# A change to a kernel

A Trainium2 kernel in Tile. Each change is traced through the code before it is run; then its result is given, and at the end why.

## The inputs

From the reference program:

~~~python
D_MODEL = 1024
BATCH = 1
SEQ = 256
DEPTH = 2
N_EVEN = (DEPTH + 1) // 2
N_ODD = DEPTH // 2
GROUP_WIDTH = D_MODEL // 2
RET_HEADS = 4
RET_HEAD_DIM = GROUP_WIDTH // RET_HEADS
RET_W = RET_HEADS * RET_HEAD_DIM
RET_THETA = 10000.0
DIFF_HEADS = 4
DIFF_HEAD_DIM = GROUP_WIDTH // (2 * DIFF_HEADS)
DIFF_V_DIM = 2 * DIFF_HEAD_DIM
DIFF_QK_W = 2 * DIFF_HEADS * DIFF_HEAD_DIM
DIFF_V_W = DIFF_HEADS * DIFF_V_DIM
ROPE_THETA = 500000.0
DIFF_ROT_DIM = DIFF_HEAD_DIM // 4
MLA_HEADS = 4
MLA_Q_RANK = 256
MLA_KV_RANK = 128
MLA_NOPE = 64
MLA_ROPE = 32
MLA_V = GROUP_WIDTH // MLA_HEADS
GLA_HEADS = 4
GLA_K_DIM = GROUP_WIDTH // 2 // GLA_HEADS
GLA_V_DIM = GROUP_WIDTH // GLA_HEADS
GLA_K_W = GLA_HEADS * GLA_K_DIM
GLA_V_W = GLA_HEADS * GLA_V_DIM
GLA_GATE_RANK = 16
GLA_TAU = 16.0
CHUNK = 64
Q_BLOCK = 128
N_GROUPS = 4
EXPERTS_PER_GROUP = 8
N_EXPERTS = N_GROUPS * EXPERTS_PER_GROUP
TOP_K_IN_GROUP = 2
D_EXPERT = 512
MOE_BLOCK = 128
ALPHA = (2.0 * DEPTH) ** 0.25
def setup_inputs(seed=0):
    out = dict(first_inputs(seed))
    for name, value in second_inputs(seed + 1).items():
        if name != "x":
            out[name + "_2"] = value
    return out
def setup_inputs(seed=0):
    import zlib
    import numpy as np
    out = dict(_drawn_inputs(seed))
    spreads = {}
    factors = {'ev_lk1': 6.237,
     'ev_lq2': 6.317,
     'ev_lk2': 2.933,
     'ev_subln': 8.0,
     'od_q_norm': 8.0,
     'od_w_uq': 3.669,
     'od_kv_norm': 8.0,
     'od_gla_w2_f': 4.565,
     'od_gla_w2_b': 4.024,
     'od_gla_norm': 8.0,
     'moe_b_grp': 8.0,
     'moe_b_exp': 8.0,
     'pool_scale_2': 8.0,
     'hgrn_norm_g_2': 8.0}
    for name, (base, spread) in spreads.items():
        noise = np.random.default_rng([zlib.crc32(name.encode()), seed]).standard_normal(out[name].shape)
        drawn = base * np.exp(spread * noise) if base else spread * noise
        out[name] = __import__('jax').numpy.asarray(drawn.astype(out[name].dtype))
    for name, factor in factors.items():
        out[name] = (out[name] * factor).astype(out[name].dtype)
    return out
~~~

## The kernel

This version passes the check below. Parts that the changes do not touch are left out, as marked.

~~~python
import math
from contextlib import ExitStack, contextmanager
import numpy as np
import concourse.bass as bass
import concourse.tile as tile
from concourse import mybir
F32 = mybir.dt.float32
F32R = mybir.dt.float32r
I32 = mybir.dt.int32
U32 = mybir.dt.uint32
AF = mybir.ActivationFunctionType
ALU = mybir.AluOpType
# ... lines 13 to 15 left out
P = 128
T = 256
D = 1024
KC = D // P
# ... lines 20 to 24 left out
EPS_RMS = 1e-6
# ... lines 26 to 28 left out
class Net:
    def __init__(self, tc, es, A, ring=6):
# ... lines 31 to 35 left out
        self.sb = pool("sb", 2)
# ... lines 37 to 45 left out
        self.turn, self.slots = 0, []
        self.pairs, self.late, self.ep = 0, [], None
    def constants(self):
# ... lines 49 to 51 left out
        self.zero = s[:, P + 1:].to_broadcast([P, P])
        nc.gpsimd.memset(s[:, P:P + 1].bitcast(F32), 1.0)
        self.sums = s[:, P:P + 1].to_broadcast([P, P]), s[:, :P]
        self.any = s[:, :P].unsqueeze(1).to_broadcast([P, 4, P])
# ... lines 56 to 70 left out
    def phase(self, slots=""):
        with ExitStack() as es:
            pool = lambda name, bufs: es.enter_context(self.tc.tile_pool(name=self.nm(name), bufs=bufs, reuse_waits="tile"))
            self.turn, self.slots = 0, []
            pools = lambda: (pool("p1", 1), pool("pb", 2), pool("p2", 1))
            if slots:
                more = pool("ring2", max(slots.count("m"), 1))
                xs, ms = ["xl", "xh"], [f"m{i}" for i in range(9)][::-1]
                self.slots = [{"r": (self.ring, "w"), "m": (more, "w"), "w": (self.wk, "wl"), "e": (self.ep, "e"), "h": (None, "h"), "n": (None, "n"), "f": (None, "f")}.get(c) or ((more, ms.pop()) if c == "o" else (self.sb, xs.pop())) for c in slots]
            self.p1, self.pb, self.p2 = pools()
            yield
        self.turn, self.slots = 0, []
    def nm(self, s):
        self.n += 1
        return f"{s}_{self.n}"
    def load(self, src):
        slots = self.slots or [(self.ring, "w")]
        pool, tag = slots[self.turn % len(slots)]
        self.turn += 1
# ... lines 90 to 122 left out
    def split(self, src, n=2048, late=False):
# ... lines 124 to 126 left out
        def part(eng, a, b):
            c = slice(a, b)
            r.append(eng.tensor_tensor(lo[:, c], src[:, c], hi[:, c].bitcast(F32), ALU.subtract))
        r = [nc.scalar.copy(hi[:, :n], src[:, :n])]
        if late:
            self.late += [lambda: part(nc.gpsimd, 0, n // 2), lambda: part(nc.vector, n // 2, n)]
        else:
            part(nc.vector, 0, n)
# ... lines 135 to 139 left out
    def finish(self, n):
        for _ in range(n):
# ... lines 142 to 153 left out
    def take(self, late=False):
        w = self.ready.pop(0)
        if not self.ready:
            self.prepare(late)
        return w
    def mm3(self, out, a, b, start, stop, **k):
        mm = self.nc.tensor.matmul
        mm(out, a[0], b[0], start=start, stop=False, **k)
        mm(out, a[0], b[1], start=False, stop=False, **k)
        mm(out, a[1], b[0], start=False, stop=stop, **k)
# ... lines 164 to 170 left out
    def new_xT(self):
        self.x2 = self.sb.tile([P, KC, 2, T], F32R, tag="x2", name=self.nm("x2"), bufs=1)
        return [self.x2[:, :, i] for i in range(2)]
    def x_halves(self):
        self.new_xT()
        t = self.x2.rearrange("p k i t -> p (k i t)").bitcast(F32)
# ... lines 177 to 186 left out
    def load_gain(self, i, eng=None):
        gain = [self.new_xf().rearrange("p a b -> p (a b)") for _ in range(2)]
# ... lines 189 to 197 left out
    def turned(self, out, src, j):
        self.nc.tensor.matmul(out, src, self.ident, is_transpose=True, start=j == 0, stop=False, skip_group_check=True)
# ... lines 200 to 203 left out
    def keep_busy(self, bank, n, any=None):
        bank = bank.rearrange("p a b -> p (a b)") if len(bank.shape) == 3 else bank
        for _ in range(n):
            self.nc.tensor.matmul(bank, self.zero, self.any if any is None else any, start=True, stop=True)
    def new_xf(self):
        return self.sb.tile([P, 4, P], F32, tag="xf", name=self.nm("xf"), bufs=4)
    def norm(self, acc, ln, parts, out=None, plan=None, order=QUARTERS, first=None, idle=0):
        nc, sm = self.nc, self.sm
        V, S, G = nc.vector, nc.scalar, nc.gpsimd
        z = [self.sb.tile([P, 2, 512], F32, tag="n", name=self.nm("n")) for _ in range(2)]
        gain, offset = ln if out is not None else (ln, self.offset[1])
        tile = lambda sh, name: sm.tile([P] + sh, F32, tag=name, name=self.nm(name))
        st, mv = ([tile(sh, n) for _ in range(2)] for sh, n in (([2, 6], "bn"), ([2], "mv")))
        rs = {}
        xf = [[None] * 2 for _ in range(2)]
# ... lines 219 to 231 left out
        def busy(blk, h, n):
            pts[blk, h] = self.bank([4, P])
            self.keep_busy(pts[blk, h], n)
        def turn(blk, h):
            if (blk, h) not in pts:
                pts[blk, h] = self.bank([4, P])
            for j in range(4):
                self.turned(pts[blk, h][:, j], z[blk][:, h, j * P:(j + 1) * P], j)
            nc.tensor.matmul(pts[blk, h], offset, self.pick[:, 4 * h:4 * h + 4].unsqueeze(2).to_broadcast([P, 4, P]),
                             start=False, stop=True, skip_group_check=True)
# ... lines 242 to 249 left out
        with self.tc.manual_schedule():
# ... lines 251 to 283 left out
            turn(0, 0)
            scaled(0, 1)
            turn(0, 1)
            if plan:
# ... lines 288 to 290 left out
                plan(xf, turn, whole)
# ... lines 292 to 306 left out
            turn(1, 0)
            turn(1, 1)
# ... lines 309 to 321 left out
    def ffn(self, pre, ln_i, out=None):
        with self.phase():
            nc = self.nc
            self.pairs = 1
            o0 = [t[:, 0:T].rearrange("p (g f) -> p g f", g=2) for t in self.pair()]
# ... lines 327 to 330 left out
            xf, (xh, _) = pre(first=first)
            x2 = self.x2
            self.take()
# ... lines 334 to 336 left out
            def do_down(c, hh, hl, pieces):
                if c % 2 == 0 and c not in down:
                    down[c] = self.take()
                dh, dl = down[c - c % 2]
                for blk, h in pieces:
                    s = slice((c % 2) * D + h * 512, (c % 2) * D + h * 512 + 512)
                    bs = slice(blk * P, (blk + 1) * P)
                    self.mm3(acc[blk][h], (hh[:, bs], hl[:, bs]), (dh[:, s], dl[:, s]), False, c == NFC - 1, skip_group_check=True)
# ... lines 345 to 347 left out
            def summed(h, bank):
                nc.vector.tensor_reduce(h, bank.rearrange("p i t -> p t i"), AX.X, ALU.add)
# ... lines 350 to 357 left out
            pair = lambda: [self.pb.tile([P, T], F32, tag=t, name=self.nm(t)) for t in ("sl", "h")]
            sl0, h0 = pair()
            for blk in range(2):
                bs = slice(blk * P, (blk + 1) * P)
# ... lines 362 to 364 left out
            for c in range(1, NFC):
                wh, wl = self.take()
                if c == NFC - 1:
                    down[NFC - KEPT] = self.take()
                sl, h = pair()
                for g, t in enumerate((sl, h)):
                    ps = self.ps.tile([P, 2, T], F32, tag="ps", name=self.nm("gu"))
                    for k in range(KC):
                        s = slice((g * KC + k) * P, (g * KC + k + 1) * P)
                        nc.tensor.matmul(ps, wh[:, s], x2[:, k], start=k == 0, stop=False, skip_group_check=True)
                        nc.tensor.matmul(ps[:, 0], wl[:, s], xh[:, k], start=False, stop=k == KC - 1, skip_group_check=True)
# ... lines 376 to 378 left out
                    if c == 1 and g == 0:
                        pt = self.bank([T])
# ... lines 381 to 389 left out
            down[NFC - 2] = self.take()
# ... lines 391 to 409 left out
    def router(self, w):
# ... lines 411 to 416 left out
        def logits(xf, blk, h):
            if blk == h == 0:
                bank = self.acc.tile([P, 512], F32, tag="a00", name=self.nm("pl"))
                b["pl"] = bank[:, 0:80].rearrange("p (b e) -> p b e", b=2)
                b["pr"] = bank[:, 80:176].rearrange("p (b e) -> p b e", b=3)
# ... lines 422 to 484 left out
    def turn_x(self, xf, blk, h):
        pt = self.bank([512])
# ... lines 487 to 489 left out
    def gather_mm(self, pg, S, xr, q, start, stop):
        per = pg.shape[1]
        for j in range(per):
            for i, v in enumerate(xr):
                for b in range(2):
                    self.nc.tensor.matmul(pg[:, j], v[:, b, q * per + j], S[:, b], start=start and j + i + b == 0,
                                          stop=stop and i == len(xr) - 1 and b == 1, skip_group_check=True)
# ... lines 497 to 503 left out
    def gather(self, S, n, xr, xg, q, s=0):
        pg = self.bank([512 // n, n])
        self.gather_mm(pg, S, xr, q, True, True)
        self.gather_out(pg[:, :, s:], xg[:, :, s:], q)
    def slot_map(self, S, gcol, h=None):
# ... lines 509 to 516 left out
        for i in range(n):
            ST = self.pb.tile([P, 2, P], F32R, tag="ST", name=self.nm("ST"), bufs=3)
            gs = self.pb.tile([P, 1], F32, tag="gs", name=self.nm("gs"), bufs=3)
            for o in range(n):
                src, dst = (slice(64 * k, 64 * k + 64) if n == 2 else slice(0, P) for k in (i, o))
# ... lines 522 to 527 left out
    def expert_in(self, pu, i, xg, ws):
        for half, w in enumerate(ws):
# ... lines 530 to 547 left out
    def expert_down(self, hT, wd, gs, plain=False):
        nc = self.nc
        py = self.ps.tile([P, 512], F32, tag="ps", name=self.nm("py"))
        for j, w in enumerate(wd):
# ... lines 552 to 561 left out
        for jj in range(2):
            r, o = (slice(64 * i, 64 * i + 64) for i in (jj, 1 - jj))
# ... lines 564 to 568 left out
    def combine(self, acc, ST, ys, which=QUARTERS):
        for b, j in which:
            self.nc.tensor.matmul(acc[b][j], ST[:, b], ys[j], start=False, stop=False, skip_group_check=True)
    def combine_last(self, acc, ST, y, b):
        for i, v in enumerate(y):
            for j in range(2):
                r = slice(64 * j, 64 * j + 64)
                self.nc.tensor.matmul(acc[b][j], ST[r, b], v[r], start=False, stop=i == 1, skip_group_check=True)
    def quarters(self, t):
        return [t[:, 512 * q:512 * q + 512] for q in range(4)]
    def load_tiles(self, src, tiles):
        n = len(tiles)
        for i, t in enumerate(tiles):
# ... lines 582 to 591 left out
    def parted_tiles(self, tag):
        if tag == "h":
            return [self.wk.tile([P, 2048], F32R, tag="wh", name=self.nm("w")).bitcast(F32)]
        if tag == "n":
            return [self.sb.tile([P, 2, 512], F32, tag="n", name=self.nm("w")).rearrange("p a b -> p (a b)") for _ in range(2)]
        return [self.new_xf().rearrange("p a b -> p (a b)") for _ in range(4)]
# ... lines 598 to 618 left out
    def _moe(self, pre, wg, wu, wd, ln_i):
# ... lines 620 to 623 left out
        self.turn = len(loaded)
        first = stream[0]
        del stream[:1 + self.turn]
        def fetch(n):
            for _ in range(min(n, len(stream))):
                if len(stream) <= 6 * (E - 9):
                    self.turn += next(i for i in range(len(self.slots)) if self.slots[(self.turn + i) % len(self.slots)][0])
                pool, tag = self.slots[self.turn % len(self.slots)]
                if pool:
                    loaded.append(self.quarters(self.load(stream.pop(0))))
                else:
                    self.turn += 1
                    loaded.append(self.load_tiles(stream.pop(0), self.parted_tiles(tag)))
        w = self.routes
        fetch(len(self.slots) - 3 - self.turn)
# ... lines 639 to 649 left out
        xr = [self.wk.tile([P, 2, KC, P], F32R, tag="wl", name=self.nm("xr")) for _ in range(2)]
        AC, V = nc.scalar, nc.vector
        b0 = {}
        def plan(xf, turn, whole):
            half = lambda t, h: t[:, :, 64 * h:64 * h + 64]
            def raw(blk, h):
                if h == 0:
                    x0.append(self.sb.tile([P, 2, 512], F32, tag="n", name=self.nm("x0")).rearrange("p a b -> p (a b)").rearrange("p (k f) -> p k f", k=KC))
# ... lines 658 to 663 left out
            for h in range(2):
                whole(0, h)
                logits(xf, 0, h)
                turn(1, h)
# ... lines 668 to 689 left out
            for g in range(2):
                pg = self.bank([4, 64])
                for k in range(4):
                    for b in range(2):
                        nc.tensor.matmul(pg[:, k], x0[b][:, 4 * g + k], S0[:, b], start=k + b == 0, stop=b == 1, skip_group_check=True)
# ... lines 695 to 701 left out
        def overflow():
            total = nc.values_load(nbi[0:1, 32:33], min_val=0, max_val=96)
            with tc.If(total > 0):
                ov = [self.sb.tile([P, 2, 512], F32, tag="n", name=self.nm("ov")) for _ in range(2)]
# ... lines 706 to 708 left out
                with tc.For_i(0, E, 1) as e:
                    n_e = nc.values_load(nbi[0:1, bass.ds(e, 1)], min_val=0, max_val=3)
                    with tc.For_i(0, n_e, 1) as b:
# ... lines 712 to 730 left out
                        pu = self.bank([2, 256])
                        for i, v in enumerate((vg, vu)):
# ... lines 733 to 735 left out
                        for i in range(2):
                            for j in range(2):
                                po = self.bank([512])
                                nc.tensor.matmul(po, ST[:, i], y[j], start=True, stop=True)
                                nc.vector.tensor_tensor(ov[i][:, j], ov[i][:, j], po, ALU.add)
                for i in range(2):
                    for j in range(2):
                        nc.tensor.matmul(acc[i][j], self.ident, ov[i][:, j], start=False, stop=False, skip_group_check=True)
# ... lines 744 to 749 left out
        for e in range(E):
            fetch(6 - len(loaded))
            ws = [loaded.pop(0) for _ in range(6)]
# ... lines 753 to 760 left out
            with tc.manual_schedule(engines={PE}):
                pu = self.bank([2, 256])
# ... lines 763 to 795 left out
    def pair(self):
        self.pairs = 1 - self.pairs
        return [self.acc.tile([P, 512], F32, tag=f"a{self.pairs}{h}", name=self.nm("pr")) for h in range(2)]
    def granule_tok(self, x, k0, outs, first, last, blks=(0, 1), w=None, **k):
        n = outs[0].shape[-1]
        wh, wl = w or self.take()
        for blk in blks:
            bs = slice(blk * P, (blk + 1) * P)
            for j in range(4):
                s = slice(j * n, (j + 1) * n)
                self.mm3(outs[blk], (x[0][:, k0 + j, bs], x[1][:, k0 + j, bs]), (wh[:, s], wl[:, s]),
                         first and j == 0, last and j == 3, **k)
    def granule_feat(self, x, k0, outs, first, last):
        wh, wl = self.take()
        for c in range(4):
            for j in range(4):
                s = slice(j * 512 + c * P, j * 512 + c * P + P)
                self.mm3(outs[c // 2][:, c % 2], (wh[:, s], wl[:, s]), (x[0][:, k0 + j], x[1][:, k0 + j]),
                         first and j == 0 and c % 2 == 0, last and j == 3, skip_group_check=True)
    def first_slab(self, pre, n=512, whole=False):
        self.pairs = 1
        o = [t[:, :n] for t in self.pair()]
# ... lines 818 to 823 left out
        for _ in range(1 + whole):
            self.take()
        return xf, x, o
    def rest_slab(self, x, o):
        self.granule_tok(x, 4, o, False, True)
    def slab(self, x, between=(), n=512, feat=False):
        o = [t[:, :n] for t in self.pair()]
        if feat:
            o = [t.rearrange("p (c t) -> p c t", c=2) for t in o]
        f = self.granule_feat if feat else self.granule_tok
        f(x, 0, o, True, False)
        for g in between:
            g()
        f(x, 4, o, False, True)
        return o
    def out_proj(self, mT, ks, acc, ends=None, late=True, both=False):
        skip = dict(skip_group_check=True)
        o = lambda h: [acc[0][h], acc[1][h]]
        if both:
            v = self.take()
            zero = lambda b: self.granule_tok(mT, 4 * ks, o(0), False, not ends, (b,), v, **skip)
        else:
            self.granule_tok(mT, 4 * ks, o(0), False, not ends, **skip)
        w = self.take(late and not ends)
        one = lambda b: self.granule_tok(mT, 4 * ks, o(1), False, not ends, (b,), w, **skip)
        if not ends and both:
            return [lambda b=b: (zero(b), one(b)) for b in range(2)]
# ... lines 851 to 854 left out
    def bank(self, shape):
        return self.ps.tile([P] + shape, F32, tag="ps", name=self.nm("ps"))
# ... lines 857 to 868 left out
    def mean_square_scale(self, z, heads, width, eps, center):
        nc, sm = self.nc, self.sm
        n = 2 * heads
        mv = sm.tile([P, n, 2], F32, tag="msv", name=self.nm("msv"))
        for blk in range(2):
            for h in range(heads):
                st = sm.tile([P, 6], F32, tag="mss", name=self.nm("mss"), bufs=4)
                nc.vector.bn_stats(st, z[blk][:, h * width:(h + 1) * width])
                nc.vector.bn_aggr(mv[:, blk * heads + h], st)
# ... lines 878 to 895 left out
    def transpose_p(self, p):
        nc = self.nc
        pt = self.bank([2, T])
# ... lines 899 to 904 left out
    def rope_tok(self, z, cs, heads, half, eng=None):
        eng = eng or self.nc.gpsimd
        t = self.pb.tile([P, 4, heads, half], F32, tag="rope", name=self.nm("rope"), bufs=1)
        for b in range(2):
            x1, x2 = z[:, b, :, 0:half], z[:, b, :, half:2 * half]
            c = cs[:, 0, b].unsqueeze(1).to_broadcast([P, heads, half])
            s = cs[:, 1, b].unsqueeze(1).to_broadcast([P, heads, half])
            t = self.pb.tile([P, 4, heads, half], F32, tag="rope", name=self.nm("rope"), bufs=1)
            for i, (u, v) in enumerate(((x1, c), (x2, s), (x2, c), (x1, s))):
                eng.tensor_tensor(t[:, i], u, v, ALU.mult)
            eng.tensor_tensor(x1, t[:, 0], t[:, 1], ALU.subtract)
            eng.tensor_tensor(x2, t[:, 2], t[:, 3], ALU.add)
# ... lines 917 to 920 left out
    def _mixer0(self, pre, ln_i, early=lambda t: None):
# ... lines 922 to 925 left out
        e = [self.shared_tile() for _ in range(2)]
# ... lines 927 to 937 left out
        decay = [new([2, T], "decay") for _ in range(4)]
# ... lines 939 to 943 left out
        def decays(last):
# ... lines 945 to 947 left out
            for h in range(4):
                t = pb.tile([P, 2, T], F32, tag="sme", name=self.nm("dtmp"), bufs=4)
                nc.gpsimd.tensor_scalar(t, dist[0], dec[:, h:h + 1], 0.0, ALU.mult, ALU.add)
                nc.vector.scalar_tensor_tensor(decay[h], dist[1], dec[:, 4 + h:5 + h], t, ALU.mult, ALU.add)
                nc.scalar.activation(decay[h], decay[h], AF.Exp)
# ... lines 953 to 969 left out
        def turn(z, zT):
            for h2 in range(2):
                pt = self.bank([2, T])
                for j in range(2):
                    for b in range(2):
                        h = 2 * h2 + j
                        nc.tensor.transpose(pt[:, j, b * P:(b + 1) * P], z[:, b, 2 * h:2 * h + 2].rearrange("p a d -> p (a d)"), self.ident)
                self.evac(zT[:, 2 * h2:2 * h2 + 2], pt, h2)
        od, ro = {}, {}
        pr, pT, rT = {}, {}, {}
        def scores(h):
            e, r = [], []
            for i in range(2):
                rows = slice(64 * i, 64 * i + 64)
                s = self.bank([2, T])
                for b in range(2):
                    nc.tensor.matmul(s[:, b], dT[0][rows, h, b * P:(b + 1) * P], dT[1][rows, h], start=True, stop=True)
                ei, ri = self.softmax_parts(s, 64.0 ** -0.5)
                e.append(ei)
                r.append(ri)
            nc.vector.tensor_scalar(r[1], r[1], nlam, None, ALU.mult)
            for b in range(2):
                nc.scalar.activation(e[0][:, b], e[0][:, b], AF.Copy, scale=r[0][:, b:b + 1])
                nc.vector.scalar_tensor_tensor(e[0][:, b], e[1][:, b], r[1][:, b:b + 1], e[0][:, b], ALU.mult, ALU.add)
            pr[h] = e[0]
        def turn_p(h):
            pT[h] = self.transpose_p(pr[h])
        def values(p, v, o, h):
            if not o:
                o[0] = pb.tile([P, 2, 512], F32, tag="dqk", name=self.nm("o"))
            po = self.bank([2, P])
# ... lines 1001 to 1004 left out
        def diff_norm():
            o = od[0]
            _, rs = self.mean_square_scale([o[:, 0], o[:, 1]], 4, P, EPS_RMS, False)
# ... lines 1008 to 1012 left out
        def rotary(i, o2):
            cb = rot[:, 0].unsqueeze(1).to_broadcast([P, 2, T])
            sb = rot[:, 1].unsqueeze(1).to_broadcast([P, 2, T])
            for c2 in range(2):
# ... lines 1017 to 1019 left out
                nc.vector.tensor_tensor(zz[0:64], zs[64:128], sb[64:128], ALU.mult)
                nc.vector.tensor_tensor(zz[64:128], zs[0:64], sb[0:64], ALU.mult)
                nc.vector.tensor_tensor(z, zs, cb, ALU.mult)
                nc.gpsimd.tensor_tensor(z, z, zz, ALU.add)
        def ret_scores(h):
            st = self.bank([2, T])
            for sb in range(2):
                nc.tensor.matmul(st[:, sb], kT[:, h, sb * P:(sb + 1) * P], qT[:, h], start=True, stop=True)
            rT[h] = pb.tile([P, 2, T], F32, tag="sme", name=self.nm("rpT"), bufs=4)
            nc.vector.scalar_tensor_tensor(rT[h], st, float(RET_SCALE), decay[h], ALU.mult, ALU.mult)
# ... lines 1030 to 1040 left out
        zk = dqk(self.slab(x, [lam, lambda: turn(zq, dT[0])]))
        o = self.slab(x, [lambda: turn(zk, dT[1])])
        last = by_token(dv, o, self.evac)[0]
        scores(0)
        o = self.slab(x, [lambda: scores(1), lambda: decays(last), lambda: turn_p(0)], feat=True)
        rotary(0, o)
        scores(2), turn_p(1), values(pT, dv, od, 0)
        early("eee")
        o = self.slab(x, [lambda: scores(3), lambda: values(pT, dv, od, 1)], feat=True)
        rotary(1, o)
        turn_p(2)
        o = self.slab(x, [lambda: turn_p(3), lambda: values(pT, dv, od, 2)])
# ... lines 1053 to 1056 left out
        o = self.slab(x, [lambda: values(rT, rv, ro, 0), lambda: ret_scores(2), lambda: values(rT, rv, ro, 1), lambda: ret_scores(3),
# ... lines 1058 to 1065 left out
        self.out_proj(mT, 1, acc, lambda b: self.put_T(ro[0][:, b], b, 0, mT))
        parts = self.out_proj(mT, 0, acc)
        return lambda **k: self.norm(acc, ln, parts, order=HALVES, idle=6, **k)
    def decay_consts(self, dirs):
        t = []
        for d in range(dirs):
            t.append(self.p1.tile([P, 512], F32, name=self.nm("cum")))
            self.nc.sync.dma_start(t[d], self.A["c_cum"][d])
        m = self.mask = self.p1.tile([P, 2, T], F32, name=self.nm("mask"))
        self.nc.sync.dma_start(m, self.A["c_mask"])
        return t, m.bitcast(U32)
    def decay_sums(self, g, cum, rev):
        out = []
        for b in range(2):
            ps = self.bank([3, P])
            o = 128 * (1 - b)
            self.nc.tensor.matmul(ps, g[b], cum[:, o:o + 384], start=True, stop=True)
            out.append((ps[:, 0:1], ps[:, 1:3]) if b == 0 else (ps[:, 1:2], ps[:, 0:3:2]))
        return out
    def decay_factors(self, g, cum, qT, kT, rev, scale, most, lim):
        nc, pb = self.nc, self.pb
        sums = self.decay_sums(g, cum, rev)
        mid = pb.tile([P, T], F32, tag="mid", name=self.nm("mid"))
        e = pb.tile([P, 4, T], F32, tag="dfe", name=self.nm("dfe"), bufs=1)
        for b in range(2):
            bs = slice(b * P, (b + 1) * P)
            m1, m23 = sums[b]
            nc.vector.tensor_scalar(mid[:, bs], m1[:, 0], float(lim), -float(lim), ALU.min, ALU.max)
            order = (2, 3) if b == 0 else (3, 2)
            for j in range(2):
                nc.scalar.activation(e[:, order[j], bs], m23[:, j], AF.Exp, scale=float(scale))
        nc.scalar.activation(e[:, 0], mid, AF.Exp, scale=float(scale))
        nc.scalar.activation(e[:, 1], mid, AF.Exp, scale=-float(scale))
        nc.vector.tensor_reduce(most, mid, AX.X, ALU.max, apply_absolute_value=True)
        f = pb.tile([P, 4, T], F32, tag="dff", name=self.nm("dff"))
        nc.vector.tensor_tensor(f[:, 0], e[:, 0], qT, ALU.mult)
        nc.vector.tensor_tensor(f[:, 1], e[:, 1], kT, ALU.mult)
        lo, hi = (qT, kT) if rev else (kT, qT)
        for j, n in ((2, 64), (3, 128)):
            v = lambda z: z.rearrange("p (m c i) -> p m c i", c=2, i=n)
# ... lines 1106 to 1118 stand in the diff
                far = slice(o, o + 64)
# ... lines 1120 to 1134 stand in the diff
        nc.vector.tensor_reduce(m, most, AX.X, ALU.max)
        pt = self.ps.tile([1, P], F32, tag="ps", name=self.nm("dop"))
        nc.tensor.transpose(pt, m, self.ident)
        m1 = sm.tile([1, 1], F32, tag="dom1", name=self.nm("dom1"))
        nc.vector.tensor_reduce(m1, pt, AX.X, ALU.max)
        mi = sm.tile([1, 1], I32, tag="domi", name=self.nm("domi"))
        nc.vector.tensor_scalar(mi, m1, float(lim) * 0.999, 64.0, ALU.is_ge, ALU.mult)
        return mi
    def decay_exact(self, n, g, cum, qT, kT, rev, scale, heads):
        nc, tc, pb = self.nc, self.tc, self.pb
        sums = self.decay_sums(g, cum, rev)
        C = pb.tile([P, T], F32, tag="dxc", name=self.nm("dxc"), bufs=1)
        for b in range(2):
            nc.vector.tensor_copy(C[:, b * P:(b + 1) * P], sums[b][0][:, 0])
        SF = []
        for _ in heads:
            SF.append(pb.tile([P, 2, T], F32, tag="sme", name=self.nm("sf"), bufs=4))
            nc.vector.memset(SF[-1], 0.0)
        blocks = lambda z: z.rearrange("p (n i) -> p n i", i=64)
        with tc.For_i(0, n, 1) as j:
            cj = self.sm.tile([P, 4, 1], F32, tag="dxj", name=self.nm("dxj"))
            kj = self.sm.tile([P, 4, 1], F32, tag="dxk", name=self.nm("dxk"))
            oh = self.sm.tile([P, 2], F32, tag="dxo", name=self.nm("dxo"))
            nc.vector.tensor_copy(cj, blocks(C)[:, :, bass.ds(j, 1)])
            nc.vector.tensor_copy(kj, blocks(kT)[:, :, bass.ds(j, 1)])
            nc.vector.tensor_copy(oh, self.ident.rearrange("p (c i) -> p c i", i=64)[:, :, bass.ds(j, 1)])
            w = pb.tile([P, T], F32, tag="dxw", name=self.nm("dxw"), bufs=1)
            nc.vector.tensor_tensor(blocks(w), blocks(C), cj.to_broadcast([P, 4, 64]), ALU.subtract)
            nc.vector.tensor_scalar(w, w, 0.0, None, ALU.min)
            nc.scalar.activation(w, w, AF.Exp, scale=float(scale))
            nc.vector.tensor_tensor(w, w, qT, ALU.mult)
            nc.vector.tensor_tensor(blocks(w), blocks(w), kj.to_broadcast([P, 4, 64]), ALU.mult)
            for (rows, _), sf in zip(heads, SF):
                ps = self.bank([T])
                nc.tensor.matmul(ps, self.ones[rows], w[rows], start=True, stop=True)
                for b in range(2):
                    for c in range(2):
                        s = slice(128 * b + 64 * c, 128 * b + 64 * c + 64)
                        nc.vector.scalar_tensor_tensor(sf[:, b, s], ps[:, s], oh[:, c:c + 1], sf[:, b, s], ALU.mult, ALU.add)
        mask = pb.tile([P, 2, T], F32, tag="sme", name=self.nm("maskx"), bufs=4)
        nc.vector.memset(mask, 0.0)
        for b in range(2):
            for c in range(2):
                p = slice(64 * c, 64 * c + 64)
                t = slice(128 * b + 64 * c, 128 * b + 64 * c + 64)
                if rev:
# ... lines 1181 to 1183 left out
        for (_, PT), sf in zip(heads, SF):
# ... lines 1185 to 1189 left out
    def _mixer1(self, pre, ln_i, early=lambda t: None):
# ... lines 1191 to 1194 left out
        zT = [p1.tile([96, 4, T], F32, name=self.nm("zT")) for _ in range(2)]
        e = self.shared_tile()
        lT = e[:, 0:3 * T].rearrange("p (k t) -> p k t", k=3)
        qt = e[:, 3 * T:6 * T].rearrange("p (b h d) -> p b h d", b=2, h=4)
# ... lines 1199 to 1218 left out
        kt = e[:, 896:1664].rearrange("p (b h d) -> p b h d", b=2, h=4)
# ... lines 1220 to 1223 left out
        def gates():
# ... lines 1225 to 1228 left out
            for b in range(2):
                pz = self.bank([512])
# ... lines 1231 to 1234 left out
        def latents():
            _, rq = self.mean_square_scale([c[:, b, 0:256] for b in range(2)], 1, 256, EPS_RMS, False)
            _, rk = self.mean_square_scale([c[:, b, 256:384] for b in range(2)], 1, 128, EPS_RMS, False)
            for b in range(2):
                for (s, r, w) in ((slice(0, 256), rq, qn), (slice(256, 384), rk, kvn)):
                    nc.vector.scalar_tensor_tensor(c[:, b, s], c[:, b, s], r[:, b:b + 1], w, ALU.mult, ALU.mult)
            self.rope_tok(kr, cs16, 1, 16)
        def turn_latents():
            for b in range(2):
                pt = self.bank([3, P])
# ... lines 1245 to 1247 left out
        def expand(b):
            bs = slice(b * P, (b + 1) * P)
            pq = self.bank([4, 96])
            for j in range(2):
                nc.tensor.matmul(pq, lT[:, j, bs], wuq[:, j], start=j == 0, stop=j == 1)
            self.evac(qt[:, b], pq, 0)
            for h2 in range(2):
                pk = self.bank([2, 192])
                nc.tensor.matmul(pk, lT[:, 2, bs], wukv[:, 384 * h2:384 * h2 + 384], start=True, stop=True)
                self.evac(kt[:, b, 2 * h2:2 * h2 + 2, 0:64], pk[:, :, 0:64], 0)
                self.evac(v[:, b, 2 * h2:2 * h2 + 2], pk[:, :, 64:192], h2, 1.0 / ALPHA)
            nc.gpsimd.tensor_copy(kt[:, b, :, 64:96], kr[:, b].to_broadcast([P, 4, 32]))
        def turn(i, z):
            for h2 in range(2):
                pt = self.bank([2, T])
                for j in range(2):
                    for b in range(2):
                        nc.tensor.transpose(pt[0:96, j, b * P:(b + 1) * P], z[:, b, 2 * h2 + j], self.ident)
                self.evac(zT[i][:, 2 * h2:2 * h2 + 2], pt[0:96], h2)
        pr, pT = {}, {}
        def scores(h):
            s = self.bank([2, T])
            for b in range(2):
                nc.tensor.matmul(s[:, b], zT[0][:, h, b * P:(b + 1) * P], zT[1][:, h], start=True, stop=True)
            e, r = self.softmax_parts(s, 96.0 ** -0.5)
            for b in range(2):
                nc.scalar.activation(e[:, b], e[:, b], AF.Copy, scale=r[:, b:b + 1])
            pr[h] = e
        def turn_p(h):
            pT[h] = self.transpose_p(pr[h])
        def values(h):
            po = self.bank([T])
            for kb in range(2):
                nc.tensor.matmul(po, v[:, kb, h], pT[h][:, kb], start=kb == 0, stop=kb == 1)
            nc.scalar.copy(mT[0][:, h], po)
            nc.vector.tensor_tensor(mT[1][:, h], po, mT[0][:, h].bitcast(F32), ALU.subtract)
        gT = p1.tile([P, 4, T], F32, name=self.nm("gT"))
        gvg = p2.tile([P, 2, 2, 512], F32, name=self.nm("gvg"))
        def turn_gqk(z):
            for j2 in range(2):
                pt = self.bank([2, T])
                for j in range(2):
                    for b in range(2):
                        k = 2 * j2 + j
                        nc.tensor.transpose(pt[:, j, b * P:(b + 1) * P], z[:, b, k * P:(k + 1) * P], self.ident)
                self.evac(gT[:, 2 * j2:2 * j2 + 2], pt, j2, 0.125 if j2 == 0 else 1.0)
        lim = 80.0 * 16.0
        most = p2.tile([P, 4], F32, name=self.nm("most"))
        args = lambda d, ch: ([g[:, b, 256 * d + 128 * ch:256 * d + 128 * ch + 128] for b in range(2)], cum[d], gT[:, ch], gT[:, 2 + ch], d == 1)
        fs = {}
        def factors(u):
            ch, d = u // 2, 1 - u % 2
# ... lines 1300 to 1307 stand in the diff
                    nc.vector.copy_predicated(PT[2 * ch + j], mask, F)
        o = self.slab(x, [gates, latents])
        gqk = self.sb.tile([P, 2, 512], F32, tag="n", name=self.nm("gqk"))
        for b in range(2):
            self.evac(gqk[:, b], o[b], b)
        turn_latents()
        o = self.slab(x, [lambda: turn_gqk(gqk), lambda: expand(0)])
        for b in range(2):
            self.evac(gvg[:, 0, b], o[b], b)
# ... lines 1317 to 1328 stand in the diff
        mi = self.decay_overflow(most, lim)
        scores(3), turn_p(2), values(1), decay(3)
        turn_p(3), values(2), values(3)
        self.prefetch()
        early("x")
        steps = nc.values_load(mi, min_val=0, max_val=64)
        with self.tc.If(steps > 0):
            for ch in range(2):
                for d in range(2):
                    self.decay_exact(steps, *args(d, ch), 1.0 / 16.0,
                                     [(slice(64 * j, 64 * j + 64), PT[2 * ch + j]) for j in range(2)])
        go = self.gated_heads(PT, gvg, False)
        ln = self.load_gain(ln_i, nc.scalar)
        self.out_proj(mT, 0, acc, lambda b: self.put_T(go[:, b], b, 4, mT))
        parts = self.out_proj(mT, 1, acc)
        return lambda **k: self.norm(acc, ln, parts, order=HALVES, idle=6, **k)
    def weighted_gate(self, g, z, w):
        for b in range(2):
            last = self.nc.scalar.activation(g[:, b], z[b], AF.Silu)
            v = g[:, b].rearrange("p (h d) -> p h d", h=4)
            self.nc.gpsimd.tensor_tensor(v, v, w.unsqueeze(1).to_broadcast([P, 4, P]), ALU.mult)
        return last
    def gated_heads(self, PT, vg, causal):
        nc, sm = self.nc, self.sm
        go = self.sb.tile([P, 2, 512], F32, tag="n", name=self.nm("go"))
        heads = [slice(h * P, (h + 1) * P) for h in range(4)]
        po = [self.bank([4, P]) for _ in range(2)]
        for b in range(2):
            n = b + 1 if causal else 2
            for h in range(4):
                for sb in range(n):
                    nc.tensor.matmul(po[b][:, h], PT[h][:, sb, b * P:(b + 1) * P], vg[:, 0, sb, heads[h]], start=sb == 0, stop=sb == n - 1)
        for b in range(2):
            mv = sm.tile([P, 4, 2], F32, tag="ghv", name=self.nm("ghv"))
            for h in range(4):
                st = sm.tile([P, 6], F32, tag="mss", name=self.nm("mss"), bufs=4)
                nc.vector.bn_stats(st, po[b][:, h])
                nc.vector.bn_aggr(mv[:, h], st)
            var = sm.tile([P, 4], F32, tag="ghr", name=self.nm("ghr"))
            nc.vector.tensor_tensor(var, mv[:, :, 0], mv[:, :, 0], ALU.mult)
            nc.vector.tensor_tensor(var, var, mv[:, :, 1], ALU.add)
            rs = self.root(var, EPS_RMS, 4)
            for h in range(4):
                nc.vector.scalar_tensor_tensor(go[:, b, heads[h]], po[b][:, h], rs[:, h:h + 1], vg[:, 1, b, heads[h]], ALU.mult, ALU.mult)
# ... lines 1373 to 1386 left out
    def _mixer2(self, pre, layer, ln_i):
# ... lines 1388 to 1416 left out
            nc.scalar.activation(lt, dd, AF.Abs)
            self.exp_ln(lt)
            nc.vector.scalar_tensor_tensor(lt, dd, 0.0, lt, ALU.min, ALU.subtract)
            ldiff = p1.tile([P, 4], F32, name=self.nm("ldiff"))
            nc.vector.tensor_tensor(ldiff, lt[:, 1], lt[:, 0], ALU.subtract)
        kT = p1.tile([P, 4, T], F32, name=self.nm("kT"))
        lf = p1.tile([P, 4, T], F32, name=self.nm("lf"))
        g = p1.tile([P, 2, 512], F32, name=self.nm("g"))
        def gates(o2):
            for c2 in range(2):
                hs = slice(2 * c2, 2 * c2 + 2)
                z, out = o2[c2], lf[:, hs]
                t = pb.tile([P, 2, T], F32, tag="sme", name=self.nm("lsf"), bufs=4)
                nc.scalar.activation(t, z, AF.Abs)
                self.exp_ln(t)
                nc.vector.scalar_tensor_tensor(kT[:, hs], z, 0.0, t, ALU.max, ALU.add)
                nc.vector.scalar_tensor_tensor(out, z, 0.0, t, ALU.min, ALU.subtract)
                if not layer:
                    nc.scalar.activation(kT[:, hs], kT[:, hs], AF.Exp, scale=-1.0)
                    continue
                for j in range(2):
                    h = 2 * c2 + j
                    nc.scalar.activation(kT[:, h], kT[:, h], AF.Exp, scale=-1.0, bias=lt[:, 1, h:h + 1])
                    nc.vector.tensor_scalar(out[:, j], out[:, j], ldiff[:, h:h + 1], None, ALU.add)
                nc.scalar.activation(t, out, AF.Abs)
                self.exp_ln(t)
                nc.vector.scalar_tensor_tensor(out, out, 0.0, t, ALU.max, ALU.add)
                for j in range(2):
                    h = 2 * c2 + j
                    nc.vector.tensor_scalar(out[:, j], out[:, j], lt[:, 0, h:h + 1], None, ALU.add)
        def turn_gates(b):
            pt = self.bank([512])
            for h in range(4):
                nc.tensor.transpose(pt[:, h * P:(h + 1) * P], lf[:, h, b * P:(b + 1) * P], self.ident)
            self.evac(g[:, b], pt, b)
        qT = p1.tile([P, 4, T], F32, name=self.nm("qT"))
        u = p1.tile([P, 2, 512], F32, name=self.nm("u"))
        most = p1.tile([P, 4], F32, name=self.nm("most"))
        args = lambda h: ([g[:, b, h * P:(h + 1) * P] for b in range(2)], cum[0], qT[:, h], kT[:, h], False)
        fs = {}
# ... lines 1457 to 1463 stand in the diff
            pp = self.bank([T])
            gs = slice(gi * P, (gi + 1) * P)
            nc.tensor.matmul(pp[:, 0:144], u[:, 0, gs], band[:, gi, 0:144], start=True, stop=False, skip_group_check=True)
            nc.tensor.matmul(pp[:, 128:256], u[:, 1, gs], band[:, gi, 144:272], start=False, stop=True, skip_group_check=True)
            pls[gi] = pb.tile([P, T], F32, tag="pl", name=self.nm("pl"))
            self.evac(pls[gi], pp, gi)
        def mapped(gi):
            py = self.bank([T])
            nc.tensor.matmul(py, pw[:, gi], pls[gi], start=True, stop=True)
            nc.scalar.activation(mT[0][:, gi], py, AF.Copy, scale=psc[:, gi:gi + 1])
            nc.vector.scalar_tensor_tensor(mT[1][:, gi], py, psc[:, gi:gi + 1], mT[0][:, gi].bitcast(F32), ALU.mult, ALU.subtract)
        gates(self.slab(x, feat=True))
        o = self.slab(x)
        for b in range(2):
            self.evac(gvg[:, 0, b], o[b], b)
        o2 = self.slab(x, feat=True)
        for c2 in range(2):
            self.evac(qT[:, 2 * c2:2 * c2 + 2], o2[c2], c2, P ** -0.5)
        turn_gates(0), turn_gates(1)
        factors(0)
        o = self.pair()
        steps = [[], [lambda: factors(1)], [lambda: decay(0), lambda: factors(2)], [lambda: decay(1), lambda: factors(3)]]
        for i in range(2):
            w = self.take()
            for b in range(2):
                for step in steps[2 * i + b]:
                    step()
                self.granule_tok(x, 4 * i, o, i == 0, i == 1, (b,), w)
        for b in range(2):
            self.evac(u[:, b], o[b], b)
        decay(2)
        mi = self.decay_overflow(most, lim)
        acc = self.accs()
        self.residual(acc, xf, QUARTERS[2:] + QUARTERS[:2] if self.pairs == 0 else QUARTERS)
        mT = [self.p2.tile([P, KC, T], F32R, name=self.nm("mT")) for _ in range(2)]
        means(0), means(1), decay(3), mapped(0), means(2), mapped(1), means(3), mapped(2), mapped(3)
        skip = dict(skip_group_check=True)
        self.granule_tok(mT, 0, [acc[0][0], acc[1][0]], False, False, **skip)
        self.prefetch()
        steps = nc.values_load(mi, min_val=0, max_val=64)
        with self.tc.If(steps > 0):
            for h in range(4):
                self.decay_exact(steps, *args(h), 1.0, [(slice(0, P), PT[h])])
        go = self.gated_heads(PT, gvg, True)
        ln = self.load_gain(ln_i, nc.scalar)
        w = self.take()
        self.prepare()
        for b in range(2):
            self.granule_tok(mT, 0, [acc[0][1], acc[1][1]], False, False, (b,), w, **skip)
# ... lines 1513 to 1515 left out
    def start(self, src):
        def pre(first):
            nc = self.nc
            xT = self.new_xT()
            x = [self.sb.tile([P, 2, 512], F32, tag="n", name=self.nm("x")) for _ in range(2)]
            xf = [[None] * 2 for _ in range(2)]
            pts = {}
            halves = [slice(0, 1024), slice(1024, 2048)]
            with self.tc.manual_schedule():
                def load_x(blk, h, eng=nc.sync):
                    eng.dma_start(x[blk][:, h], src[blk * P:(blk + 1) * P, h * 512:(h + 1) * 512])
                def turn(blk, h):
                    pt = pts[blk, h] = self.bank([4, P])
                    for j in range(4):
                        nc.tensor.transpose(pt[:, j], x[blk][:, h, j * P:(j + 1) * P], self.ident)
# ... lines 1531 to 1546 left out
                g = [self.seq.pop(0) for _ in range(2)]
                w = [self.ring.tile([P, 2048], F32, tag="w", name=self.nm("w")) for _ in range(2)]
# ... lines 1549 to 1556 left out
                for _ in range(2):
# ... lines 1558 to 1562 left out
                turn(0, 0)
                turn(1, 0)
                self.keep_busy(self.acc.tile([P, 512], F32, tag="a10", name=self.nm("kb")), 3, self.zero.unsqueeze(1).to_broadcast([P, 4, P]))
# ... lines 1566 to 1569 left out
                turn(0, 1)
                turn(1, 1)
# ... lines 1572 to 1575 left out
                for i, c in enumerate(halves):
# ... lines 1577 to 1611 left out
def pack_ffn(inp, l, k):
    c = np.ascontiguousarray
    g, u, d = (np.asarray(inp[f"ffn{k}_{n}_2"])[l] for n in ("gate", "up", "down"))
# ... lines 1615 to 1662 left out
def ln_rows(inp):
    a = {k: np.asarray(inp[k]) for k in ("ln1_g", "ln1_b", "ln2_g", "ln2_b", "ln_g_2", "ln_b_2")}
    rows = []
    for l in range(2):
        rows += [(a["ln1_g"][l], a["ln1_b"][l]), (a["ln2_g"][l], a["ln2_b"][l])]
    for l in range(2):
        rows += [(a["ln_g_2"][l, j], a["ln_b_2"][l, j]) for j in range(3)]
    return np.stack([np.stack(r) for r in rows])
# ... lines 1671 to 1751 left out
~~~

## The check

Each version is built for the chip and then run in the instruction-level simulator with its race detector on. The run must end, and the outputs must be finite and agree with the reference within bounds. A version can fail by a data race, a semaphore race, a deadlock, NaN or inf, wrong values, a read of memory that it has not written, or a refusal by the build. The simulator fills memory that was never written with NaN and refuses most reads of bytes that still belong to an earlier tile. Tile gives a tile its slot at its first write; tiles of one tag take their slots in the order in which the code first writes them, while other ready work may be reordered; a deadlock over slots is found when the kernel is built. The race detector takes semaphore waits and drains, with what follows from them, as order. Queue order serves between TensorE's matmuls and transposes, except in the row-tile case below; on another engine it does not order a compute instruction's write after an earlier compute instruction's read, whatever the distance. It also counts as data races, when nothing orders them, two engines on one PSUM bank and 32-partition quadrant, reads included; two matmuls from different row tiles of one tiling mode into one bank and quadrant; and two Pool instructions in which different Q7 cores both read or both write the same 16 partitions, the cores being counted from each operand's start partition. A wait on an engine's compute instruction covers its earlier compute instructions. Most reads of SBUF or PSUM bytes last written under another tensor's name are refused, padding included.

## Change 1, to the kernel above

~~~diff
--- before.py
+++ after.py
@@ -1106,13 +1106,12 @@
             for c, z in ((0, lo), (1, hi)):
                 nc.gpsimd.tensor_tensor(v(f[:, j])[:, :, c], v(e[:, j])[:, :, c], v(z)[:, :, c], ALU.mult)
         return f
-    def decay_scores(self, f, rows, rev):
-        mm = self.nc.tensor.matmul
-        F = self.bank([2, T])
-        q1, k1, x2, x3 = (f[rows, i] for i in range(4))
-        mm(F.rearrange("p a (c t) -> p (a c) t", t=P), self.zero, self.any, start=True, stop=False, skip_group_check=True)
-        def piece(part, sb, t, lhs, rhs):
-            mm(F[part, sb, t], lhs, rhs, start=False, stop=False, skip_group_check=True)
+    def decay_scores(self, f, heads, rev):
+        banks = [self.bank([2, T]) for _ in heads]
+        q, k, x2, x3 = range(4)
+        def piece(part, sb, lhs, s, rhs, t, start=False):
+            for rows, F in zip(heads, banks):
+                self.nc.tensor.matmul(F[part, sb, t], f[rows, lhs, s], f[rows, rhs, t], start=start, stop=False, skip_group_check=True)
         for b in range(2):
             for c in range(2):
                 o = 128 * b + 64 * c
@@ -1120,15 +1119,14 @@
                 for h in range(2):
                     s = slice(o + 32 * h, o + 32 * h + 32)
                     near = slice(o, o + 32) if rev else slice(o + 32, o + 64)
-                    piece(slice(64 * c + 32 * h, 64 * c + 32 * h + 32), b, far if (h == 1) == rev else near,
-                          k1[:, s], q1[:, far if (h == 1) == rev else near])
+                    piece(slice(64 * c + 32 * h, 64 * c + 32 * h + 32), b, k, s, q, far if (h == 1) == rev else near, b == 0)
             h0, h1 = slice(128 * b, 128 * b + 64), slice(128 * b + 64, 128 * b + 128)
             s, t = (h1, h0) if rev else (h0, h1)
-            piece(slice(64, 128) if rev else slice(0, 64), b, t, x2[:, s], x2[:, t])
+            piece(slice(64, 128) if rev else slice(0, 64), b, x2, s, x2, t)
         b0, b1 = slice(0, 128), slice(128, 256)
         s, t = (b1, b0) if rev else (b0, b1)
-        piece(slice(0, 128), 1 if rev else 0, t, x3[:, s], x3[:, t])
-        return F
+        piece(slice(0, 128), 1 if rev else 0, x3, s, x3, t)
+        return banks
     def decay_overflow(self, most, lim):
         nc, sm = self.nc, self.sm
         m = sm.tile([P, 1], F32, tag="dom", name=self.nm("dom"))
@@ -1300,8 +1298,7 @@
             fs[u] = self.decay_factors(*args(d, ch), 1.0 / 16.0, most[:, u:u + 1], lim)
         def decay(u):
             ch, d = u // 2, 1 - u % 2
-            for j in range(2):
-                F = self.decay_scores(fs[u], slice(64 * j, 64 * j + 64), d == 1)
+            for j, F in enumerate(self.decay_scores(fs[u], [slice(64 * j, 64 * j + 64) for j in range(2)], d == 1)):
                 if d:
                     nc.scalar.copy(PT[2 * ch + j], F)
                 else:
@@ -1317,12 +1314,19 @@
         expand(1)
         self.rope_tok(qt[:, :, :, 64:96], cs16, 4, 16)
         PT = [p2.tile([P, 2, T], F32, tag=f"v{i}", name=self.nm("PT")) for i in range(4)]
-        o = self.slab(x, [lambda: factors(0), lambda: turn(0, qt), lambda: turn(1, kt)])
+        o = self.pair()
+        steps = [[lambda: factors(0)], [lambda: turn(0, qt), lambda: turn(1, kt), lambda: scores(0)],
+                 [lambda: decay(0), lambda: factors(1)], [lambda: scores(1), lambda: turn_p(0)]]
+        for i in range(2):
+            w = self.take()
+            for b in range(2):
+                self.granule_tok(x, 4 * i, o, i == 0, i == 1, (b,), w)
+                for step in steps[2 * i + b]:
+                    step()
         early("ee")
         self.weighted_gate(gvg[:, 1], o, gn)
         mT = self.new_mT()
-        scores(0), decay(0), factors(1)
-        scores(1), turn_p(0), decay(1), factors(2)
+        decay(1), factors(2)
         acc = self.accs()
         self.residual(acc, xf)
         scores(2), turn_p(1), values(0), decay(2), factors(3)
@@ -1457,7 +1461,7 @@
         def factors(h):
             fs[h] = self.decay_factors(*args(h), 1.0, most[:, h:h + 1], lim)
         def decay(h):
-            F = self.decay_scores(fs[h], slice(0, P), False)
+            F, = self.decay_scores(fs[h], [slice(0, P)], False)
             nc.vector.copy_predicated(PT[h], mask, F)
         pls = {}
         def means(gi):
~~~

### Trace

1. The hunks, in order.
- Hunk 1: `decay_scores` takes a list `heads` and one `ps` bank `[2, T]` per head. The matmul `mm(F..., self.zero, self.any, start=True, ...)` over the whole bank is removed. `piece` gains `start`.
- Hunk 2: the four diagonal pieces of `b == 0` carry `start=True`. All other pieces carry `start=False`. The list of banks is returned.
- Hunk 3: `decay(u)` in `_mixer1` calls once for both heads, then runs `nc.scalar.copy(PT[...], F)` or `copy_predicated(PT[...], mask, F)`.
- Hunk 4: the third slab of `_mixer1` is unrolled. `scores(0)`, `decay(0)` and `factors(1)` move between the `granule_tok` calls, `scores(1)` and `turn_p(0)` directly after the last one. Touches `o`, `ps`, `dfe`, `dff`, `mid`, `sme`.
- Hunk 5: `_mixer2` unpacks a single bank.

2. Which bytes the removed matmul wrote. F is `[128, 2, 256]` fp32, 2 KiB per partition, one bank. Its flat column is `256*sb + t`. The zero matmul wrote all 128 partitions by 512 columns with 0.0 under F's name and set all written-bits. Nothing in the diff replaces it.

3. The loop by hand, `rev=False`. Here `far = slice(o, o+64)`, `near = o+32:o+64`, and `far` is taken when h = 0.
- b=0, c=0: h=0 writes partitions 0-31, sb 0, t 0:64, start. h=1 writes 32-63, t 32:64, start.
- b=0, c=1: h=0 writes 64-95, t 64:128, start. h=1 writes 96-127, t 96:128, start.
- x2 piece: partitions 0-63, sb 0, t 64:128.
- b=1: partitions 0-31, sb 1, t 128:192; 32-63, t 160:192; 64-95, t 192:256; 96-127, t 224:256. x2 piece: 0-63, t 192:256.
- x3 piece: partitions 0-127, sb 0, t 128:256.

4. Do the new flags give right sums in the written parts? The Trainium skill, page "PSUM — Partial Sum Buffer", states that `first_mm` clears the bits of the whole bank on the quadrants written, leaves the data alone, and that a later matmul without it overwrites where the bit is clear. The four `b == 0` pieces each hit their own quadrant once, and matmuls complete in program order on TensorE. In quadrant 0 the flat columns are 0:64, 64:128, 384:448, 448:512, 128:256, all disjoint. In quadrant 1 they are 32:64, 64:128, 416:448, 448:512, 128:256. Quadrants 2 and 3 are disjoint likewise. Every piece overwrites, so written parts hold the correct products.

5. The loop for `rev=True`. `near = o:o+32`, and `far` is taken when h = 1.
- b=0: partitions 0-31, t 0:32; 32-63, t 0:64; 64-95, t 64:96; 96-127, t 64:128, all sb 0 with start. x2 piece: 64-127, t 0:64.
- b=1, sb 1: 0-31, t 128:160; 32-63, t 128:192; 64-95, t 192:224; 96-127, t 192:256. x2 piece: 64-127, t 128:192.
- x3 piece: 0-127, sb 1, t 0:128.
- Never written: sb 0, t 128:256 on all 128 partitions (flat columns 128:256), and also partitions 0-31 sb 0 t 32:128, partitions 32-63 t 64:128, partitions 64-95 t 96:128, plus the matching corners in sb 1.

6. Who reads those holes? `decay(0)` has `ch, d = 0, 1 - 0 % 2 = 1`, so `rev=True` and the branch is `nc.scalar.copy(PT[2 * ch + j], F)`. The operand is the whole `F`, all 512 columns and 128 partitions. Columns 128:256 have no writer under this tile's name. The slot of tag `ps` has served many earlier tiles (`pt`, `pz`, `pq`, `pk`, and the `decay_sums` banks of `factors(0)`), so those bytes were last written under another tensor's name. The check refuses such a read. This copy lies outside any `tc.If`, so it runs on every schedule.

7. Does the order of mixers bring the fault sooner or elsewhere? The `rev=False` readers are `copy_predicated(PT[h], mask, F)`, also given the whole `F`. By step 3, sb 1 t 0:128 has no writer on any partition. The source operand covers those bytes whatever the mask selects. The call order of the mixers is in lines left out. Either reader touches bytes of an earlier tile, and the unmasked copy of step 6 is reached for certain.

8. Could a row-tile conflict come first? `piece` now alternates head 0 (rows 0:64) and head 1 (rows 64:128), which are different row tiles. They write `banks[0]` and `banks[1]`, two tiles alive together, so two different banks. Within one bank all pieces share the same `rows`. The removed zero matmul had 128 rows and gave no semaphore wait of its own beyond the wait for the slot's release, which now falls on the first writers of the tile. A bank's earlier tile is released only after its last reader, on another engine, so earlier matmuls of another row tile into that bank are ordered through that reader's wait. No conflict is shown by the printed lines.

9. Slots of `ps`. Two banks are now live at once in `decay`. The pool's `bufs` is left out. `gated_heads` holds `po = [self.bank([4, P]) for _ in range(2)]`, but it fills one before the other, so it does not prove much. `decay_sums` keeps two banks and `mean`-style code aside, `norm` keeps several `pts`; `decay_factors` reads `sums[0]` and `sums[1]` after both are written in code order, which is consistent with at least two slots. Both banks are first written in allocation order, bank 0 then bank 1, and both are released by the copies that follow directly. No cycle appears with two slots or more.

10. The unrolled slab. `take()` is called twice, as in `slab`. For `o[b]`, i=0 gives `first=True` with start at j=0, and i=1 gives `last=True` with stop at j=3. `o[0]` and `o[1]` are separate `acc` tiles, so the starts do not clear each other. The data order holds: `factors(0)` precedes `decay(0)`, `turn(0, qt)` and `turn(1, kt)` precede `scores(0)`, and `scores(0)` precedes `turn_p(0)`.

11. SBUF tags. `dff` has two slots: `factors(1)` follows `decay(0)`, and `factors(2)` follows `decay(1)`, so the slot of `fs[0]` is free by then. `dfe` with `bufs=1` is released inside each `decay_factors`. The sequence scores(0), scores(1), turn_p(0), scores(2), turn_p(1) is the same relative order, so slot demand of the softmax tiles is unchanged. PT tiles, tags `v0` and `v1`, are now first written before `early("ee")` and `weighted_gate`. Other users of these tags are in lines left out.

12. Operand legality. Outputs start at partitions 0, 32, 64, 96 with 32, 64 or 128 columns of `lhsT`, and both inputs share `rows`. Shapes equal the earlier ones; only the flags differ. `start=True` on a 32-partition piece with `skip_group_check=True` is a column-tile write that clears its own quadrant only.

13. Weighing. The flags are sound for the written triangle, and no race or slot cycle follows from the printed lines. The removed zero matmul was the only writer of the rest of F, and `nc.scalar.copy(PT[2 * ch + j], F)` reads all of it. The read of bytes left by an earlier `ps` tile is certain on every schedule and is met before any NaN or wrong value can reach an output. The forecast is a refused read of another tile's data.

Verdict before the run: it reads memory that it has not written, or goes out of bounds (chance of passing: 3 in 100).

### Result

The version read memory that it had not written, or went out of bounds.

~~~text
RuntimeError: Attempt to read data for psum tensor ps_1006_5378 (id: 256) accessed memory that's potentially conflicting with
  - ps_976_5244 (line 856, 
~~~

## Why change 1 failed

Another version passed the same check. Against the failing version:

~~~diff
--- before.py
+++ after.py
@@ -1109,9 +1109,11 @@
     def decay_scores(self, f, heads, rev):
         banks = [self.bank([2, T]) for _ in heads]
         q, k, x2, x3 = range(4)
-        def piece(part, sb, lhs, s, rhs, t, start=False):
+        for F in banks:
+            self.nc.tensor.matmul(F.rearrange("p a (c t) -> p (a c) t", t=P), self.zero, self.any, start=True, stop=False, skip_group_check=True)
+        def piece(part, sb, lhs, s, rhs, t):
             for rows, F in zip(heads, banks):
-                self.nc.tensor.matmul(F[part, sb, t], f[rows, lhs, s], f[rows, rhs, t], start=start, stop=False, skip_group_check=True)
+                self.nc.tensor.matmul(F[part, sb, t], f[rows, lhs, s], f[rows, rhs, t], start=False, stop=False, skip_group_check=True)
         for b in range(2):
             for c in range(2):
                 o = 128 * b + 64 * c
@@ -1119,7 +1121,7 @@
                 for h in range(2):
                     s = slice(o + 32 * h, o + 32 * h + 32)
                     near = slice(o, o + 32) if rev else slice(o + 32, o + 64)
-                    piece(slice(64 * c + 32 * h, 64 * c + 32 * h + 32), b, k, s, q, far if (h == 1) == rev else near, b == 0)
+                    piece(slice(64 * c + 32 * h, 64 * c + 32 * h + 32), b, k, s, q, far if (h == 1) == rev else near)
             h0, h1 = slice(128 * b, 128 * b + 64), slice(128 * b + 64, 128 * b + 128)
             s, t = (h1, h0) if rev else (h0, h1)
             piece(slice(64, 128) if rev else slice(0, 64), b, x2, s, x2, t)
~~~

The rule is the check's, and the message applies it: most reads of bytes last written under another tensor's name are refused. The change drops the `self.zero` matmul, the only writer of all 512 columns of `F`. With `rev` true the pieces fill 192, 256, 320 and 384 columns in the four quadrants. The Trainium skill, page "PSUM — Partial Sum Buffer", states that a starting matmul clears written-bits, not data. The holes therefore keep bytes of `ps_976_5244` when `ps_1006_5378` is read whole.

The message names no instruction. The reader is likely `nc.scalar.copy(PT[2 * ch + j], F)` in `decay(0)`. That copy and both `copy_predicated` reads stand in the passing kernel, protected by the zero matmul. The repair's `for F in banks:` restores it per bank, which covers all three.

Likely only the checker objects, and on a chip (not run) the stale bytes would do no harm. The holes for `rev` lie where `t` is in a later 32-block than the key, and `decay(1)` must overwrite those through `mask` for the passing results to be right. The forward holes must be unselected, or in `_mixer1` the copied reverse scores would be lost. Neither `c_mask` nor the line that gives `_mixer2` its `mask` is printed, so this is inferred. On that reading the repair silences the check and leaves the outputs unchanged.

The trace in hindsight. Step 6 decided it, on the holes listed in step 5. The trace did not ask whether `mask` later discards the stale bytes, so it left chip harm open. Step 7's second fault, `copy_predicated` over a partly written `F`, is absent from the passing version. Step 2's 0.0 rested on left-out lines, step 8 on assumed release waits, step 9 on an unprinted `bufs`, step 11 on unprinted users of `v0` and `v1`. The failing version built, so no slot deadlock exists. The passing version keeps the alternating heads and the unrolled slab, which settles steps 10 and 11 for the simulator only. It also restores the zero matmul, so step 8's claim about order without that matmul stays untested beyond the read at which the failing run stopped.

To carry over. When a matmul that fills a whole PSUM tile is replaced by `start=True` on partial pieces, list the partitions and columns the pieces write and compare them with each reader's full operand, masked readers included, since the start flag clears bits and not data.
